# A change to a kernel

A Trainium2 kernel in raw Bass. Each change is traced through the code before it is run; then its result is given, and at the end why.

## The inputs

From the reference program:

~~~python
D_MODEL = 2048
BATCH = 1
SEQ = 256
DEPTH = 1
CHUNK = 64
MLSTM_HEADS = 8
MLSTM_WIDTH = D_MODEL
MLSTM_HEAD_DIM = MLSTM_WIDTH // MLSTM_HEADS
QK_CONV_WIDTH = 4
POOL_GROUPS = 4
POOL_WIDTH = D_MODEL // 2
POOL_GROUP_DIM = POOL_WIDTH // POOL_GROUPS
POOL_WINDOWS = (2, 4, 8, 16)
RMS_EPS = 1e-6
IN_SPLITS = (MLSTM_WIDTH, MLSTM_WIDTH, MLSTM_WIDTH, MLSTM_WIDTH, MLSTM_WIDTH,
             MLSTM_HEADS, MLSTM_HEADS, POOL_WIDTH, POOL_WIDTH, D_MODEL, D_MODEL)
IN_WIDTH = 5 * MLSTM_WIDTH + 2 * MLSTM_HEADS + 2 * POOL_WIDTH + 2 * D_MODEL
N_META = 16
D_MIX = D_MODEL
Q_BLOCK = 128
ROPE_THETA = 10000.0
A_HEADS = 8
A_QK_DIM = 64
A_V_DIM = 2 * A_QK_DIM
A_WIDTH = A_HEADS * A_V_DIM
B_HEADS = 8
B_Q_LORA = 512
B_KV_LORA = 256
B_NOPE = 128
B_ROPE = 64
B_V_DIM = 128
B_WIDTH = B_HEADS * B_V_DIM
A_Q_COLS = A_HEADS * 2 * A_QK_DIM
A_K_COLS = A_HEADS * 2 * A_QK_DIM
A_V_COLS = A_WIDTH
A_G_COLS = A_WIDTH
B_CQ_COLS = B_Q_LORA
B_CKV_COLS = B_KV_LORA
def setup_inputs(seed=0):
    out = dict(first_inputs(seed))
    for name, value in second_inputs(seed + 1).items():
        if name != "x":
            out[name + "_2"] = value
    return out
def setup_inputs(seed=0):
    import zlib
    import numpy as np
    out = dict(_drawn_inputs(seed))
    spreads = {}
    factors = {'mlstm_i_bias': 64.0,
     'qk_conv_b': 8.0,
     'mlstm_norm_w': 2.725,
     'attn_norm_w_2': 6.274,
     'diff_lambda_2': 2.871,
     'diff_subln_w_2': 32.357,
     'mla_q_norm_w_2': 8.0,
     'mla_kv_norm_w_2': 8.0,
     'final_norm_w_2': 8.195}
    for name, (base, spread) in spreads.items():
        noise = np.random.default_rng([zlib.crc32(name.encode()), seed]).standard_normal(out[name].shape)
        drawn = base * np.exp(spread * noise) if base else spread * noise
        out[name] = jnp.asarray(drawn.astype(out[name].dtype))
    for name, factor in factors.items():
        out[name] = (out[name] * factor).astype(out[name].dtype)
    return out
~~~

## The kernel

This version passes the check below. Parts that the changes do not touch are left out, as marked.

~~~python
import math
import numpy as np
import concourse.bass as bass
from concourse import mybir
F32 = mybir.dt.float32
F32R = mybir.dt.float32r
ACT = mybir.ActivationFunctionType
ALU = mybir.AluOpType
AX = mybir.AxisListType
P = 128
D = 2048
S = 256
# ... lines 13 to 15 left out
TOK = S // P
# ... lines 17 to 22 left out
COLS = 512
SLOT_KC = 2
SLOT = SLOT_KC * COLS
RING = 4
LEAD = 3
GROUP = KC // SLOT_KC
# ... lines 29 to 53 left out
FIRST, SLOTS = first_slots()
# ... lines 55 to 64 left out
    out, last = [], []
# ... lines 66 to 70 left out
        last = of
    return out
LAYOUTS = slot_layouts()
OUT_ORDER = (0, 2, 1, 3)
# ... lines 75 to 88 left out
SMALL, SMALL_W = packed((
# ... lines 90 to 94 left out
CONST, CONST_W = packed((
    ("ones", 128), ("dmask", S), ("inv", 64), ("rel", KEYS),
    ("slope", 8), ("cos", L2), ("sin", L2), ("rot", 128)))
def build_program(nc, ctx, x, meta, w_stream, w_gates, pool_w, small_in, const_in, post_w, final_w, out):
# ... lines 99 to 101 left out
    R_X, R_C, R_Y, R_Z, R_V, R_T = 51200, 86016, 118784, 152064, 168704, 185088
# ... lines 103 to 105 left out
    raw = [sb(f"raw{r}", [P, SLOT_KC, COLS], F32, r * KB4) for r in range(RING)]
    wh_at = [sb(f"wh{r}", [P, SLOT_W], F32R, RING * KB4 + r * 4 * SLOT_W) for r in range(RING)]
    wl_at = [sb(f"wl{r}", [P, SLOT_W], F32R, RING * KB4 + (RING + r) * 4 * SLOT_W) for r in range(RING)]
    def slot_view(slot, layout):
        first, pitch = layout
        return slot[:, first:first + SLOT_KC * pitch].rearrange("p (c n) -> p c n", n=pitch)[:, :, 0:COLS]
    xh = sb("xh", [P, KC * S + RAMP[KC]], F32R, R_X)
    xl = sb("xl", [P, KC * S + RAMP[KC]], F32R, R_X + 16640)
    def ramped(t):
        return lambda kc: t[:, kc * S + RAMP[kc]:(kc + 1) * S + RAMP[kc]]
    def headed(head, t):
        return lambda kc: head[:, kc, :] if kc < AT_HEAD else ramped(t)(kc)
# ... lines 118 to 121 left out
    def plain(t):
        return lambda kc: t[:, kc, :]
# ... lines 124 to 131 left out
    xn = sb("xn", [P, TOK, D], F32, R_Y)
    xsq = sb("xsq", [P, TOK, D], F32, R_C)
# ... lines 134 to 159 left out
    cqn = sb("cqn", [P, TOK, COLS], F32, R_T)
    sqs = sb("sqs", [P, COLS], F32, R_T + 4352)
    sqk = sb("sqk", [P, 2, L2], F32, R_T + 4352)
    diagk = sb("diagk", [P, L2], F32, R_T + 2 * 4352)
    stat = sb("stat", [P, 144], F32, T4)
    x2h = sb("x2h", [P, KC, L2], F32R, R_X)
    x2l = sb("x2l", [P, KC, L2], F32R, R_X + 17408)
    metan = sb("metan", [META, D], F32, R_V)
    metasq = sb("metasq", [META, D], F32, R_T)
# ... lines 169 to 176 left out
    qhalf = [qst[0], small[:, slice(*SMALL["lambda"])]]
# ... lines 178 to 198 left out
    yn = sb("yn", [P, TOK, D], F32, R_C)
    finalw = sb("finalw", [P, D], F32, R_C + 16384)
    yw = sb("yw", [P, COLS], F32, R_X)
    x1r = sb("x1r", [P, TOK, D], F32, R_Y)
    ps = nc.alloc_psum_tensor("ps", [P, 8, 512], F32)
    def sm(name, a=0, n=None):
        lo, hi = SMALL[name]
        return small[:, lo + a:lo + a + (n or hi - lo - a)]
    def cn(name, a=0, n=None, p=P):
        lo, hi = CONST[name]
        return const[0:p, lo + a:lo + a + (n or hi - lo - a)]
# ... lines 210 to 218 left out
    on = sb("on", [P, TOK, D], F32, R_Z)
    postw = sb("postw", [P, D], F32, R_T + 2 * 4352)
    xr = sb("xr", [P, TOK, D], F32, R_Y)
# ... lines 222 to 226 left out
    raw_in = [sem(f"raw_in{r}") for r in range(RING)]
# ... lines 228 to 230 left out
    s_tile = sem("first_tile_summed")
    psum_free = [sem("psum_free0"), sem("psum_free1")]
    def wait(eng, s, v):
        if not isinstance(v, int) or v > 0:
            eng.wait_ge(s, v)
    def group_numbers():
        at, outp = 0, {}
        for name, kinds, times in STAGES:
            outp[name] = at
            at += times * len(kinds)
# ... lines 241 to 252 stand in the diff
                if before:
                    before(k)
                if isinstance(n, int) and n + k == 0:
                    pe.wait_ge(s_first_low, 1)
                else:
                    wait(pe, split_done, n + k + 1)
            r = (ring + k) % RING
            layout = LAYOUTS[(n if like is None else like) + k]
            whr, wlr = slot_view(wh_at[r], layout), slot_view(wl_at[r], layout)
            def free(c, at):
                if k == 0 and c == 0:
                    for s, v, o in frees:
                        if o == at:
                            wait(pe, s, v)
            two = tokens and tokens.stop - tokens.start <= S
            js = range(1 if tiles else cols // P)
            by_columns = half and k in (0, kcs // SLOT_KC - 1)
            for c, j in [(c, j) for j in js for c in range(SLOT_KC)] if by_columns else [
                    (c, j) for c in range(SLOT_KC) for j in js]:
                kc = k * SLOT_KC + c
                if isinstance(n, int) and n + k == 0 and (c, j) == (1, 0):
                    pe.wait_ge(split_done, 1)
                a, z = kc == 0, kc == kcs - 1
# ... lines 276 to 286 stand in the diff
                    free(c, j)
                    pe.matmul(out_at(j), whr[:, c, f], hi(kc)[:, tokens], start=st, stop=False,
                              skip_group_check=True)
                    pe.matmul(out_at(j), whr[:, c, f], lo(kc)[:, tokens], start=False, stop=False,
                              skip_group_check=True)
                    last = pe.matmul(out_at(j), wlr[:, c, f], hi(kc)[:, tokens], start=False, stop=z,
# ... lines 293 to 299 stand in the diff
    def turned_chunk(c):
        bank = (4, 6, 2, 4)[c // 4] + c % 4 // 2
        return ps[:, bank, (c % 2) * S:(c % 2) * S + S]
    def half_bank(parity):
        return lambda j: ps[:, 2 * parity + j // 2, (j % 2) * S:(j % 2) * S + S]
    def whole_bank(first, width=COLS):
        return lambda m: ps[:, first + m, 0:width]
    def banks(parity):
        return ps[:, 2 * parity:2 * parity + 2, :].rearrange("p b (j s) -> p (b j) s", j=2)
    def turned_out(t):
        bank = TURNED_BANK[t]
# ... lines 311 to 349 left out
    pair = {name: sem("pair_" + name) for name in (
        "queries", "scores_d", "scores_m", "max_d", "exp_d", "mix", "max_m", "exp_m", "turned_d", "kept_d",
        "sums_d", "squares", "mean", "rstd", "scale", "normed_d", "turned_m", "kept_m",
# ... lines 353 to 355 left out
    s_out_gated, s_out_high, s_out_low, s_final_w_in, s_x1_back, s_y_summed, s_y_squares, s_y_mean, s_y_rstd, s_y_scaled = (
        sem("out_gated"), sem("out_high"), sem("out_low"), sem("final_w_in"), sem("x1_back"), sem("y_summed"),
        sem("y_squares"), sem("y_mean"), sem("y_rstd"), sem("y_scaled"))
# ... lines 359 to 363 left out
    def _(sp):
        sp.dma_start(small[:, 0:SMALL_FIRST], small_in[:, 0:SMALL_FIRST]).then_inc(s_small, 16)
        for n in range(RING):
            q = slice(n * COLS, (n + 1) * COLS)
# ... lines 368 to 373 left out
        with sp.Fori(1, SLOTS // RING) as i:
            for r in range(RING):
                sp.wait_ge(split_done, i * RING + (r - RING + 1))
                sp.dma_start(raw[r][:, :, :], w_stream[bass.ds(i * RING + r, 1), :, :, :].rearrange(
                    "o p c n -> p (o c) n")).then_inc(raw_in[r], 16)
        for n in range(SLOTS - SLOTS % RING, SLOTS):
            sp.wait_ge(split_done, n - RING + 1)
            sp.dma_start(raw[n % RING][:, :, :], w_stream[n]).then_inc(raw_in[n % RING], 16)
        for c in range(6):
            m, q = c // 3, slice((1 + c % 3) * COLS, (2 + c % 3) * COLS)
            sp.wait_ge(s_y_scaled, c + 1)
            sp.dma_start(out[m * P:(m + 1) * P, q], yn[:, m, q]).then_inc(s_out, 16)
# ... lines 386 to 388 left out
    def _(pe):
# ... lines 390 to 397 left out
        def warm(n, bank=0):
            for _ in range(n):
# ... lines 400 to 411 left out
        def groups(name, i, moving, token_kinds=(), before=None, before_tile=None):
            kinds = dict((a, b) for a, b, _ in STAGES)[name]
# ... lines 414 to 417 left out
            for j, kind in enumerate(kinds):
                by_token = kind in token_kinds
                pe_group(pe, FIRST[name] + i * per + off,
                         [(psum_free[j % 2], FIRST_G[name] // 2 + i * (len(kinds) // 2) + j // 2, 0)],
                         whole_bank(2 * (j % 2)) if by_token else half_bank(j % 2), moving[kind],
                         [slice(m * P, (m + 1) * P) for m in range(TOK)] if by_token else None, slice(0, S),
                         kcs=slots_of(kind) * SLOT_KC, like=FIRST[name] + one * per + off,
                         first_tile_early=name == "WO" and not in_loop and (i, j) == (1, 1),
                         before_tile=before_tile if name == "WO" and not in_loop and (i, j) == (1, 1) else None, before=before and (lambda k, j=j, kind=kind: before(j, kind, k)))
# ... lines 427 to 444 left out
        for kc in range(KC):
# ... lines 446 to 475 left out
        def turn_of(h):
# ... lines 477 to 526 left out
        def merging(i):
            groups("MG", i, {"ga": X if isinstance(i, int) else XM, "pa": Y, "gb": XM, "pb": Z},
                   before=lambda j, kind, k: projected(i, kind, k))
# ... lines 530 to 543 left out
        for i in range(2):
            groups("WO", i, {"wo": (plain(mh), plain(ml))}, token_kinds=("wo",),
                   before=lambda j, kind, k: merged_there(i, j, k), before_tile=x2_ahead)
# ... lines 547 to 580 left out
        pe_group(pe, n, [(psum_free[0], uses[0], 0)], whole_bank(0), X2, xtok, None, before=x2_there,
                 tile_order=[(k, [m]) for m in range(TOK) for k in range(2)] + [(k, range(TOK)) for k in range(2, GROUP)],
                 before_tile=x2_tile)
# ... lines 584 to 616 left out
        for stage in ("AK", "AV"):
            for j in range(2):
                pe_group(pe, FIRST[stage] + j * GROUP, both(), whole_bank(0, L2), X2, None, slice(0, L2), half=s_keys_half,
                         before=lambda k: second(stage, j, k))
                used(0, 1)
        for j in range(2):
            pe_group(pe, FIRST["AQ"] + j * GROUP, [(psum_free[j], uses[j], 0)], half_bank(j), X2, None,
                     slice(META, L2), before=lambda k: second("AQ", j, k))
            used(j)
        n = FIRST["UQ"]
        for j in range(3):
            pe_group(pe, n, [(psum_free[j], uses[j], 0)] if j < 2 else [(s_avn, 2, 0)], half_bank(j),
                     (plain(cqh), plain(cql)), None, slice(0, S), kcs=4, ring=n % RING)
# ... lines 630 to 632 left out
        n = FIRST["UKV"]
        for j in range(2):
            pe_group(pe, n, [(s_uk_kept, 1, 2)] if j else both(), lambda f: ps[:, UK_BANKS[j][f], 0:L2],
                     (plain(ckh), plain(ckl)), None, slice(0, L2), kcs=2, ring=n % RING)
# ... lines 637 to 644 left out
        for j in range(2):
            pe_group(pe, n, [(s_uk_kept, 3, 1)] if j else [(s_uk_kept, 2, 0), (s_rotation_used, 1, 2)],
                     whole_bank(UV_BANK[j]), (plain(ckh), plain(ckl)),
                     [slice(t * P, (t + 1) * P) for t in range(3)], None, kcs=2, ring=n % RING)
            n += 1
        def scores(p, odd):
            pe.wait_ge(pair["queries"], p * 4 + 4)
            for c in range(2):
                for t, (lo, w) in enumerate(((0, K0), (K0, L2))):
                    last = pe.matmul(ps[:, 2 + c, lo:lo + w], qhalf[c][:, t * P:(t + 1) * P],
                                     ak[:, bass.ds(p, 1), 0:w].rearrange("p o s -> p (o s)"), start=True, stop=True)
            last.then_inc(pair["scores_d"], 1)
            for t, (lo, w) in enumerate(((0, K0), (K0, L2))):
                pe.matmul(ps[:, 4, lo:lo + w], qst[1][:, t * P:(t + 1) * P],
                          kn[:, bass.ds(p, 1), 0:w].rearrange("p o s -> p (o s)"), start=True, stop=False)
                last = pe.matmul(ps[:, 4, lo:lo + w], qrot[odd][:, t * P:(t + 1) * P], kpe[:, 0:w],
                                 start=False, stop=True)
            last.then_inc(pair["scores_m"], 1)
        def turned(w, s):
            for at, lo in ((0, 0), (P, K0), (2 * P, K0 + P)):
                turn(ps[:, 5, at:at + P], w[:, lo:lo + P])
            for at, lo in ((0, P), (P, K0 + 2 * P)):
                last = turn(ps[0:META, 6, at:at + P], w[:, lo:lo + META])
# ... lines 668 to 675 left out
        def turn_gated(t):
# ... lines 677 to 685 left out
            for c in range(4):
                for m in range(TOK):
                    last = turn(turned_out(t)[:, c, m * P:(m + 1) * P],
                                gates[:, 4 * OUT_ORDER[t] + c, m * P:(m + 1) * P])
# ... lines 690 to 721 left out
        def gate_group(q):
            pe_group(pe, FIRST["G"] + q * GROUP, [(s_gsum, q, 0)] if not isinstance(q, int) or q else [],
                     whole_bank(0), X2, xtok, None, ring=FIRST["G"] % RING, like=FIRST["G"] + GROUP,
                     before=lambda k: attention(q, k))
# ... lines 726 to 728 left out
        with pe.Fori(1, 3) as q:
            gate_group(q)
        gate_group(3)
        for j in range(4):
            def out_there(k):
                if j == 0:
                    if k < 2:
                        quarter(H, k, 0)
                    if ("w2", k) in TURNED_AT:
                        turn_gated(TURNED_AT.index(("w2", k)))
# ... lines 739 to 745 stand in the diff
            if name in breaks:
                breaks[name]()
                prev = None
            end = FIRST[STAGES[at + 1][0]] if at + 1 < len(STAGES) and STAGES[at + 1][0] in breaks else SLOTS
            per = sum(map(slots_of, kinds))
            n0 = FIRST[name]
            def body(i, prev):
                off = 0
                for j, kind in enumerate(kinds):
                    here = n0 + i * per + off
                    for k in range(slots_of(kind)):
# ... lines 757 to 762 left out
                        if not isinstance(i, int) or here + k + LEAD < end:
                            like = n0 + (i if isinstance(i, int) else 1) * per + off + k + LEAD
                            split(here + k + LEAD, (n0 + off + k + LEAD) % RING, LAYOUTS[like])
# ... lines 766 to 784 left out
    def _(act):
        def drain():
            act.drain()
        def split(n, r, layout):
            act.wait_ge(raw_in[r], 16 * slot_turn(n, r) + 16)
            wait(act, slots_done, n - RING + 1)
            act.activation(slot_view(wh_at[r], layout), raw[r][:, :, :], ACT.Copy).then_inc(wh_done, 1)
        act.sem_inc(s_head_kept, 1)
        act.dma_start(xn[:, 1, 0:COLS], x[P:2 * P, 0:COLS]).then_inc(s_x[0], 16)
        def x_squares(m, h):
            q = slice(h * 1024, h * 1024 + 1024)
            act.wait_ge(s_x[2 * h + 1], 2 * 16)
            act.activation(xsq[:, m, q], xn[:, m, q], ACT.Square, scale=D ** -0.5,
                           accum_out=stat[:, 4 + 2 * m + h:5 + 2 * m + h])
            act.drain().then_inc(s_x_squares, 1)
        def high_parts(hi, b, name, s, halves=(0, 1)):
            for p in (2 * b + half for half in halves):
                for c in (2 * p, 2 * p + 1):
                    last = act.activation(hi(c), turned_chunk(c), ACT.Copy,
                                          scale=sm(name, c, 1))
                last.then_inc(s, 1)
        def x_high_parts(b, halves=(0, 1)):
            act.wait_ge(s_x_turned, b + 1)
            high_parts(ramped(xh), b, "norm_pre", s_x_high, halves)
# ... lines 809 to 818 left out
        def out_squares(q, m):
            act.activation(work[1][:, 0:2, :].rearrange("p a s -> p (a s)"), ps[:, 2 * (q % 2) + m, :], ACT.Square,
                           accum_out=stat[:, 12 + 4 * m + q:13 + 4 * m + q])
            act.drain()
        def y_squares(q, m):
            act.wait_ge(s_y_summed, 2 * q + m + 1)
            act.activation(sqs[:, :], yn[:, m, q * COLS:(q + 1) * COLS], ACT.Square, scale=D ** -0.5,
                           accum_out=stat[:, 12 + 4 * m + q:13 + 4 * m + q])
            act.drain().then_inc(s_y_squares, 1)
        def evac(kind, k, i, j, done):
            if kind == "qk":
                q = i * 2 + j
                if k == 1:
# ... lines 832 to 835 left out
                    for jj in range(4):
                        last = act.activation(
                            work[0][:, jj, :], work[1][:, jj, :], ACT.Identity,
                            bias=small[:, bass.ds(SMALL["conv_b"][0] + q * 4 + jj, 1)],
                            scale=small[:, bass.ds(SMALL["conv_w"][0] + q * 16 + 4 * jj + 3, 1)])
# ... lines 841 to 844 left out
            if kind == "v" and k == 0:
                act.wait_ge(slots_done, done)
                q = i * 2 + j
                for m in range(TOK):
                    last = act.activation(
                        vn[:, m, 2 * q * VW:2 * (q + 1) * VW].rearrange("p (h d) -> p h d", h=2)[:, :, 0:HD],
                        ps[:, 2 * j + m, :].rearrange("p (h d) -> p h d", h=2), ACT.Copy,
                        scale=stat[:, 2 + m:3 + m])
# ... lines 853 to 874 left out
            if kind == "ckv" and k == 0:
                act.wait_ge(slots_done, done)
                act.wait_ge(s_ckv_kept, 1)
                act.activation(sqk[:, :, :], ckvf[:, 0:2, :], ACT.Square).then_inc(s_cks, 1)
# ... lines 879 to 920 left out
        def quarter(p, k, odd, late):
# ... lines 922 to 929 left out
            if k == 0:
                if first >= 1 and not late:
                    act.wait_ge(pair["scale"], p)
                    for m in range(TOK):
                        act.activation(oall[:, bass.ds(p - 1, 1), m * P:(m + 1) * P].rearrange("p o s -> p (o s)"),
                                       ps[:, 7, m * P:(m + 1) * P], ACT.Copy,
                                       scale=stat[:, b1 + 24 + m:b1 + 25 + m])
# ... lines 937 to 939 left out
                    for m in range(TOK):
                        act.activation(oall[:, bass.ds(p + H - 1, 1), m * P:(m + 1) * P].rearrange("p o s -> p (o s)"),
                                       ps[:, 6, m * P:(m + 1) * P], ACT.Copy,
                                       scale=stat[:, b1 + 32 + m:b1 + 33 + m])
                    act.drain().then_inc(pair["normed_m"], 1)
                if here and late:
                    act.wait_ge(pair["max_d"], p + 1)
                    exps([(sbd[:, c, lo:lo + w], stat[:, b + 4 + 2 * t + c:b + 5 + 2 * t + c],
                           stat[:, b + 8 + 2 * t + c:b + 9 + 2 * t + c], 0.125)
                          for t, (lo, w) in enumerate(((0, K0), (K0, L2))) for c in range(2)], p, pair["exp_d"])
            if k == 2 and here and late:
                act.wait_ge(pair["max_m"], p + 1)
                exps([(pm[odd][:, lo:lo + w], stat[:, b + 28 + t:b + 29 + t], stat[:, b + 30 + t:b + 31 + t],
                       MLA_SCALE) for t, (lo, w) in enumerate(((0, K0), (K0, L2)))], p, pair["exp_m"])
# ... lines 954 to 957 left out
            if k == 3 and here and not late:
                act.wait_ge(pair["sums_d"], p + 1)
                for m in range(TOK):
                    act.activation(ond[:, m, :], ps[:, 7, m * P:(m + 1) * P], ACT.Square,
                                   scale=stat[:, b + 12 + 2 * m:b + 13 + 2 * m],
                                   accum_out=stat[:, b + 18 + m:b + 19 + m])
                act.drain().then_inc(pair["squares"], 1)
                keep(pair["kept_m"], pair["turned_m"])
        def attend(kind, k, i, j):
# ... lines 967 to 976 left out
            if kind == "wo" and i == 0 and j == 0 and k == 4:
                act.wait_ge(s_meta, 16)
                act.wait_ge(s_merged, 4)
                act.activation(metasq[:, :], metan[:, :], ACT.Square, accum_out=stat[0:META, 24:25])
# ... lines 981 to 991 left out
            if kind == "v" and i == 1 and j == 0 and k == 2:
# ... lines 993 to 996 left out
                act.activation(rows[:, 1, :], rows[:, 1, :], ACT.Exp, scale=-1.0)
                drain()
                act.activation(rows[:, 1, :], rows[:, 1, :], ACT.Ln, bias=1.0).then_inc(s_gate_log, 1)
            if kind == "v" and i == 1 and j == 0 and k == 5:
                act.wait_ge(s_gate_scanned, 1)
                act.activation(rows[:, 2, :], rows[:, 2, :], ACT.Exp, scale=-1.0).then_inc(s_gate_bound, 1)
# ... lines 1003 to 1023 left out
        def head_squares(h):
            act.wait_ge(s_head_denominator, h + 1)
            for m in range(TOK):
                act.activation(hn[:, m, :], ps[:, 6 + m, 0:HD], ACT.Square,
                               scale=stat[:, 2 + m:3 + m], accum_out=stat[:, 4 + m:5 + m])
            act.drain().then_inc(s_head_squares, 1)
        def x1_squares(c):
            m, q = c // 2, slice(c % 2 * 1024, c % 2 * 1024 + 1024)
            act.wait_ge(s_x1, 4 * (c % 2) + m + 3)
            act.activation(work[0][:, :, :].rearrange("p a s -> p (a s)"), xr[:, m, q], ACT.Square,
                           scale=D ** -0.5, accum_out=stat[:, 44 + c:45 + c])
# ... lines 1035 to 1038 left out
        def between():
            n = FIRST["CKQ"]
            act.wait_ge(s_tile, 1)
            out_squares(3, 0)
            act.drain().then_inc(s_out_squares, 1)
            for t in range(LEAD):
                split(n + t, (n + t) % RING, LAYOUTS[n + t])
# ... lines 1046 to 1053 left out
        def x2_first_high(m):
            act.wait_ge(s_x2_turned, m + 1)
            t = slice(m * P, (m + 1) * P)
            for c in range(4):
                last = act.activation(x2h[:, c, META:L2][:, t], turned_chunk(c)[:, t], ACT.Copy,
                                      scale=sm("attn_norm", c, 1))
                if c % 2:
                    last.then_inc(s_x2_high, 1)
        def attend_late(kind, k, i, j):
            if kind == "g":
                quarter(i * 2 + k // 4, k % 4, k // 4, True)
            if kind == "w2" and i == 0 and j == 0 and k < 2:
                quarter(H, k, 0, True)
            if kind == "g" and isinstance(i, int) and i == 3 or kind == "w2" and i == 0 and j == 0:
                for turn, b in enumerate(OUT_ORDER):
                    if (kind, k) == TURNED_AT[turn]:
                        act.wait_ge(s_out_turned, turn + 1)
# ... lines 1071 to 1078 stand in the diff
            act.activation(yn[:, m, q], yn[:, m, q], ACT.Copy, scale=stat[:, 22 + m:23 + m]).then_inc(s_y_scaled_too, 1)
            act.wait_ge(s_y_scaled_too, m + 1)
            act.dma_start(out[m * P:(m + 1) * P, q], yn[:, m, q]).then_inc(s_out, 16)
    @block.vector
    def _(dve):
        tt, ts, stt = dve.tensor_tensor, dve.tensor_scalar, dve.scalar_tensor_tensor
        def drain():
            dve.drain()
        def split(n, r, layout):
            dve.wait_ge(wh_done, n + 1)
            tt(slot_view(wl_at[r], layout), raw[r][:, :, :], slot_view(wh_at[r], layout).bitcast(F32),
               ALU.subtract).then_inc(split_done, 1)
        dve.sem_inc(s_y, 1)
        def low_parts(lo, hi, b, name, s_high, s, halves=(0, 1), ahead=0):
            for p in (2 * b + half for half in halves):
                dve.wait_ge(s_high, p + 1 + ahead)
                for c in (2 * p, 2 * p + 1):
                    last = stt(out=lo(c), in0=turned_chunk(c), scalar=sm(name, c, 1),
                               in1=hi(c).bitcast(F32), op0=ALU.mult, op1=ALU.subtract)
                last.then_inc(s, 1)
        def x_mean():
            dve.wait_ge(s_x_squares, 4)
            for m in range(TOK):
                ts(stat[:, m:m + 1], stat[:, 4 + 2 * m:5 + 2 * m], stat[:, 5 + 2 * m:6 + 2 * m], EPS,
                   ALU.add, ALU.add).then_inc(s_x_mean, 1)
        def r0_diagonal():
            dve.wait_ge(s_rstd, TOK)
            for m in range(TOK):
                ts(diag0[:, m * P:(m + 1) * P], ident, stat[:, 2 + m:3 + m], None, ALU.mult)
            dve.drain().then_inc(s_r0_diagonal, 1)
        def x_low_parts(b, halves=(0, 1)):
            low_parts(ramped(xl), ramped(xh), b, "norm_pre", s_x_high, s_x_low, halves)
# ... lines 1111 to 1121 left out
        def split_high_low(hi, lo, src, s):
            dve.tensor_copy(hi, src)
            drain()
            tt(lo, src, hi.bitcast(F32), ALU.subtract).then_inc(s, 1)
        def y_sum(q, m):
            c = slice(q * COLS, (q + 1) * COLS)
            tt(yn[:, m, c], ps[:, 2 * (1 - q % 2) + m, :], x1r[:, m, c], ALU.add).then_inc(s_y_summed, 1)
        def evac(kind, k, i, j, done):
            if kind == "qk":
# ... lines 1131 to 1138 left out
                if k in (2, 3, 4):
# ... lines 1140 to 1142 left out
                    for jj in range(4):
                        stt(out=work[0][:, jj, sh:S], in0=work[1][:, jj, 0:S - sh],
                                   scalar=small[:, bass.ds(SMALL["conv_w"][0] + q * 16 + 4 * jj + 3 - sh, 1)],
                                   in1=work[0][:, jj, sh:S], op0=ALU.mult, op1=ALU.add)
# ... lines 1147 to 1173 left out
            if kind == "u":
                u = upad
                if k == 0:
# ... lines 1177 to 1180 left out
                    tt(wa[:, :, 1:], u[:, :, 1:], u[:, :, :-1], ALU.add)
                    drain()
                if k == 1:
                    tt(wb[:, 2 - 2 * i:, 3:], wa[:, 2 - 2 * i:, 3:], wa[:, 2 - 2 * i:, 1:-2], ALU.add)
                    drain()
                if k == 2 and i == 1:
                    tt(wa[:, :, 7:], wb[:, :, 7:], wb[:, :, 3:-4], ALU.add)
                    drain()
                    tt(wb[:, 2:, 15:], wa[:, 2:, 15:], wa[:, 2:, 7:-8], ALU.add)
                    drain()
                if k == 3:
                    for gg, win in enumerate((wa, wb)):
                        f = slice(2 * gg, 2 * gg + 2)
# ... lines 1194 to 1238 left out
            if kind == "wo" and k == 1:
# ... lines 1240 to 1243 left out
                tt(on[:, :, c], ps[:, 2 * j:2 * j + 2, :],
                   postw[:, c].unsqueeze(1).to_broadcast([P, TOK, COLS]), ALU.mult).then_inc(psum_free[j], 1)
            if kind == "cq":
                if k == 3:
                    dve.wait_ge(s_cqs, 1)
                    ts(stat[:, 36:38], stat[:, 36:38], 1.0 / COLS, EPS, ALU.mult, ALU.add).then_inc(s_cqm, 1)
# ... lines 1250 to 1275 left out
            if kind == "w2" and k == 3:
                q = i * 2 + j
                dve.wait_ge(s_y_squares, 2 * q + 2)
# ... lines 1279 to 1286 left out
        def gates_scaled(i):
            dve.wait_ge(slots_done, FIRST["G"] + (i + 1) * GROUP)
# ... lines 1289 to 1309 left out
        def quarter(p, k, odd, late):
# ... lines 1311 to 1314 left out
            if k == 0 and not late:
                if first >= 1:
                    dve.wait_ge(pair["rstd"], p)
                    stt(out=stat[:, b1 + 24:b1 + 26], in0=stat[:, b1 + 12:b1 + 16].rearrange("p (t c) -> p t c", c=2)[:, :, 0],
                        scalar=0.8, in1=stat[:, b1 + 22:b1 + 24], op0=ALU.mult, op1=ALU.mult).then_inc(pair["scale"], 1)
                if here:
# ... lines 1321 to 1328 left out
                    ts(stat[:, b + 4:b + 8], stat[:, b:b + 4], -0.125, None, ALU.mult).then_inc(pair["max_d"], 1)
# ... lines 1330 to 1342 left out
            if k == 1 and late:
                if here:
# ... lines 1345 to 1351 left out
                    ts(stat[:, b + 28:b + 30], stat[:, b + 26:b + 28], -MLA_SCALE, None, ALU.mult).then_inc(
                        pair["max_m"], 1)
            if k == 3 and here and not late:
# ... lines 1355 to 1357 left out
                ts(stat[:, b + 20:b + 22], stat[:, b + 18:b + 20], 1.0 / P, EPS, ALU.mult, ALU.add).then_inc(
                    pair["mean"], 1)
        def attend(kind, k, i, j):
# ... lines 1361 to 1391 left out
            if kind == "wo" and j == 0:
                if i == 0 and k == 6:
                    dve.wait_ge(s_meta_squares, 1)
                    ts(stat[0:META, 24:25], stat[0:META, 24:25], 1.0 / D, EPS, ALU.mult, ALU.add).then_inc(s_meta_mean, 1)
                if i == 1 and k == 0:
                    dve.wait_ge(s_meta_rstd, 1)
                    ts(metan[:, :], metan[:, :], stat[0:META, 25:26], None, ALU.mult).then_inc(s_meta_normed, 1)
# ... lines 1399 to 1406 left out
            if kind == "ak" and j == 0 and k == 1:
# ... lines 1408 to 1411 left out
                dve.tensor_reduce(stat[:, 40:42], lt, AX.X, ALU.add).then_inc(s_l1, 1)
# ... lines 1413 to 1417 left out
            if kind == "ak" and j == 0 and k == 3:
                dve.wait_ge(s_cksum, 1)
                ts(stat[:, 30:33], ps[:, 5, 0:3], 1.0 / S, EPS, ALU.mult, ALU.add).then_inc(s_ckm, 1)
# ... lines 1421 to 1440 left out
            if kind == "av" and j == 0 and k == 5:
# ... lines 1442 to 1446 left out
                tt(kpe[:, :], kpe[:, :], f, ALU.add).then_inc(s_kpe, 1)
# ... lines 1448 to 1463 left out
            if kind == "uk" and j == 1 and k == 0:
# ... lines 1465 to 1470 left out
                tt(qp[:, :, :], qp[:, :, :], work[2][:, :, :], ALU.add).then_inc(s_qp, 1)
# ... lines 1472 to 1487 left out
            if kind == "v" and i == 1 and j == 0 and k == 3:
# ... lines 1489 to 1495 left out
                dve.tensor_tensor_scan(rows[:, 3, :], rows[:, 5, :], rows[:, 2, :], 0.0, ALU.add, ALU.add)
# ... lines 1497 to 1499 left out
                dve.tensor_tensor_scan(rows[:, 1, :], rows[:, 5, :], rows[:, 4, :], 0.0, ALU.add, ALU.max)
                drain()
                tt(rows[:, 2, :], rows[:, 3, :], rows[:, 1, :], ALU.add)
                ts(rows[:, 0, :], rows[:, 1, :], -1.0, None, ALU.mult)
# ... lines 1504 to 1508 left out
            if kind in ("o", "z"):
                h = i * 2 + j
                if k == 1:
                    dve.wait_ge(s_head_scores, h + 1)
                    dve.wait_ge(s_bound_in, h * 16 + 16)
                    for st in range(TOK):
                        w = S - st * P
                        stt(out=darg[:, st * S:st * S + w], in0=mrow[:, st * P:S],
                            scalar=stat[:, bass.ds(h + 32 + 8 * st, 1)], in1=cn("dmask", 0, w),
                            op0=ALU.add, op1=ALU.min)
# ... lines 1519 to 1532 left out
        def head_divided(h, k):
# ... lines 1534 to 1542 left out
            if k == 5:
                dve.wait_ge(s_head_squares, h + 1)
                ts(stat[:, 6:8], stat[:, 4:6], 1.0 / HD, EPS, ALU.mult, ALU.add).then_inc(s_head_mean, 1)
            if k == 6:
# ... lines 1547 to 1549 left out
                for m in range(TOK):
                    ts(hn[:, m, :], ps[:, 6 + m, 0:HD], stat[:, 10 + m:11 + m], None, ALU.mult)
# ... lines 1552 to 1563 left out
        def x1_rows(m, pieces):
            dve.wait_ge(s_out_rstd, m + 1)
            for q in pieces:
                c = slice(q * COLS, (q + 1) * COLS)
                stt(out=xr[:, m, c], in0=on[:, m, c], scalar=stat[:, 22 + m:23 + m], in1=xr[:, m, c],
                    op0=ALU.mult, op1=ALU.add).then_inc(s_x1, 1)
        def between():
            c3 = slice(3 * COLS, D)
            def mean(m):
                dve.wait_ge(s_out_squares, 4 + m)
                ts(stat[:, 20 + m:21 + m], stat[:, 15 + 4 * m:16 + 4 * m], 1.0 / D, stat[:, 34 + m:35 + m], ALU.mult,
                   ALU.add).then_inc(s_out_mean, 1)
# ... lines 1576 to 1580 left out
            def x2_first_low(m):
                t = slice(m * P, (m + 1) * P)
# ... lines 1583 to 1589 left out
            n = FIRST["CKQ"]
            dve.wait_ge(s_x_again, 16)
            dve.wait_ge(s_out_squares, 3)
            for m in range(TOK):
                dve.tensor_reduce(stat[:, 34 + m:35 + m], stat[:, 12 + 4 * m:15 + 4 * m], AX.X, ALU.add)
            drain()
            ts(stat[:, 34:36], stat[:, 34:36], 1.0 / D, EPS, ALU.mult, ALU.add)
# ... lines 1597 to 1599 left out
            split(n, n % RING, LAYOUTS[n])
            split(n + 1, (n + 1) % RING, LAYOUTS[n + 1])
# ... lines 1602 to 1609 left out
            split(n + 2, (n + 2) % RING, LAYOUTS[n + 2])
# ... lines 1611 to 1620 left out
                for turn in range(2):
                    if (kind, k) == GATED_AT[turn]:
                        out_gated(turn)
                if (kind, k) == ("w2", 1):
                    gate(3)
                    out_gated(3)
        run(dve, split, evac, attend, attend_late, {"CKQ": between})
        dve.wait_ge(s_y_squares, 6)
        for m in range(TOK):
            dve.tensor_reduce(stat[:, 26 + m:27 + m], stat[:, 12 + 4 * m:15 + 4 * m], AX.X, ALU.add)
# ... lines 1631 to 1647 stand in the diff
                ts(yn[:, m, c], yw[:, :] if q == 3 else yn[:, m, c], stat[:, 22 + m:23 + m], None,
                   ALU.mult).then_inc(s_y_scaled, 1)
    @block.gpsimd
    def _(pool):
        pool.memset(vn[:, :, :].rearrange("p m (h d) -> p m h d", h=H)[:, :, :, HD:VW], 1.0).then_inc(s_set, 1)
        half = sm("half", 0, 2)
        pool.wait_ge(s_small_rest, 16)
        for m in range(TOK):
            pool.wait_ge(s_x_mean, m + 1)
            pool.tensor_tensor(stat[:, 2 + m:3 + m], stat[:, m:m + 1], half[:, 0:1], ALU.pow).then_inc(s_rstd, 1)
# ... lines 1658 to 1661 left out
        def rstd(h):
            pool.wait_ge(s_head_mean, h + 1)
            pool.tensor_tensor(stat[:, 8:10], stat[:, 6:8], half, ALU.pow).then_inc(s_head_rstd, 1)
        def set_heads(hi, lo, s):
            pool.tensor_copy(hi[:, :, :], climbing(xh))
            pool.tensor_copy(lo[:, :, :], climbing(xl))
# ... lines 1668 to 1688 left out
        pool.wait_ge(slots_done, FIRST["WO"])
# ... lines 1690 to 1694 left out
        pool.tensor_tensor(stat[0:META, 25:26], stat[0:META, 24:25], sm("half", 0, 1)[0:META, :], ALU.pow).then_inc(s_meta_rstd, 1)
        for m in range(TOK):
            pool.wait_ge(s_out_mean, m + 1)
            pool.tensor_tensor(stat[:, 22 + m:23 + m], stat[:, 20 + m:21 + m], half[:, 0:1], ALU.pow).then_inc(s_out_rstd, 1)
# ... lines 1699 to 1701 left out
        pool.tensor_tensor(stat[:, 28:30], stat[:, 26:28], half, ALU.pow).then_inc(s_x1_rstd, 1)
# ... lines 1703 to 1707 left out
        const3 = sm("half", 0, 3)
        pool.wait_ge(s_cqm, 1)
        pool.tensor_tensor(stat[:, 38:40], stat[:, 36:38], half, ALU.pow).then_inc(s_cqr, 1)
        pool.wait_ge(s_ckm, 1)
        pool.tensor_tensor(stat[:, 33:36], stat[:, 30:33], const3, ALU.pow).then_inc(s_ckr, 1)
        def set_queries(p):
# ... lines 1714 to 1716 left out
            for b in range(2):
                r = slice(64 * b, 64 * b + 64)
# ... lines 1719 to 1721 left out
        def set_rotated(t, odd):
            r = slice(64 * odd, 64 * odd + 64)
# ... lines 1724 to 1726 left out
        def pair_rstd(p, odd):
            b = 64 + 40 * odd
            pool.wait_ge(pair["mean"], p + 1)
            pool.tensor_tensor(stat[:, b + 22:b + 24], stat[:, b + 20:b + 22], half, ALU.pow).then_inc(pair["rstd"], 1)
# ... lines 1731 to 1754 left out
        pool.dma_start(finalw[:, :], final_w).then_inc(s_final_w_in, 16)
        pair_rstd(H - 1, 1)
        pool.wait_ge(pair["sums_m"], H)
        pool.dma_start(x1r[:, :, :], x1_dram).then_inc(s_x1_back, 16)
        for m in range(TOK):
            pool.wait_ge(s_y_mean, m + 1)
            pool.tensor_tensor(stat[:, 22 + m:23 + m], stat[:, 20 + m:21 + m], half[:, 0:1], ALU.pow).then_inc(s_y_rstd, 1)
def small_array(v):
    a = np.zeros((P, SMALL_W), np.float32)
    def put(name, m):
        lo, hi = SMALL[name]
        a[:m.shape[0], lo:hi] = m
# ... lines 1767 to 1778 left out
    put("half", np.full((P, 4), -0.5))
# ... lines 1780 to 1786 left out
def const_array():
    a = np.zeros((P, CONST_W), np.float32)
    def put(name, m):
        lo, hi = CONST[name]
# ... lines 1791 to 1803 left out
    half = 32
# ... lines 1805 to 1815 left out
def stream_array(v):
# ... lines 1817 to 1821 left out
    q, k, vv, o, z, _, _, u, zb, ga, gb = (groups(w_in[:, a:b]) if b - a >= COLS else None
# ... lines 1823 to 1868 left out
~~~

## The check

Each version is built for the chip and then run in the instruction-level simulator with its race detector on. The run must end, and the outputs must be finite and agree with the reference within bounds. A version can fail by a data race, a semaphore race, a deadlock, NaN or inf, wrong values, a read of memory that it has not written, or a refusal by the build. The simulator fills memory that was never written with NaN and refuses most reads of bytes that still belong to an earlier tile. The race detector takes semaphore waits and drains, with what follows from them, as order. Queue order serves between TensorE's matmuls and transposes, except in the row-tile case below; on another engine it does not order a compute instruction's write after an earlier compute instruction's read, whatever the distance. It also counts as data races, when nothing orders them, two engines on one PSUM bank and 32-partition quadrant, reads included; two matmuls from different row tiles of one tiling mode into one bank and quadrant; and two Pool instructions in which different Q7 cores both read or both write the same 16 partitions, the cores being counted from each operand's start partition. A wait on an engine's compute instruction covers its earlier compute instructions. Most reads of SBUF or PSUM bytes last written under another tensor's name are refused, padding included.

## Change 1, to the kernel above

~~~diff
--- before.py
+++ after.py
@@ -241,12 +241,15 @@
         return outp
     FIRST_G = group_numbers()
     def pe_group(pe, n, frees, out_at, moving, tiles, tokens, ring=0, kcs=KC, cols=COLS, before=None,
-                 chunk=lambda kc: kc, first_tile_early=False, like=None, half=None, tile_order=None, before_tile=None):
+                 chunk=lambda kc: kc, first_tile_early=False, like=None, half=None, last_halves=False, tile_order=None, before_tile=None):
         hi, lo = moving
         steps = [(k, range(len(tiles)) if tiles else [0]) for k in range(kcs // SLOT_KC)]
         if first_tile_early:
             steps = steps[:-RING] + [(k, [m]) for m in range(len(tiles)) for k, _ in steps[-RING:]]
-        for k, turn_of in tile_order or steps:
+        last_steps = []
+        if last_halves:
+            steps, last_steps = steps[:-RING], [(k, [1], slice(h * S, h * S + S)) for h in range(2) for k, _ in steps[-RING:]]
+        for k, turn_of, part in [(k, turn_of, slice(0, cols)) for k, turn_of in tile_order or steps] + last_steps:
             if before_tile and len(turn_of) == 1:
                 before_tile(k, turn_of[0])
             if turn_of[0] == 0:
@@ -276,11 +279,14 @@
                 kc = chunk(kc)
                 if tiles:
                     for m in turn_of:
-                        o, t = out_at(m), tiles[m]
+                        t = tiles[m]
                         free(c, m)
-                        pe.matmul(o, hi(kc)[:, t], whr[:, c, 0:cols], start=a, stop=False)
-                        pe.matmul(o, hi(kc)[:, t], wlr[:, c, 0:cols], start=False, stop=False)
-                        last = pe.matmul(o, lo(kc)[:, t], whr[:, c, 0:cols], start=False, stop=z)
+                        halves = last_halves and m == 1
+                        for w in [w for w in (slice(0, S), slice(S, cols)) if w.start >= part.start and w.stop <= part.stop] if halves else [part]:
+                            o = ps[:, 1 if w.start == 0 else 4, 0:S] if halves else out_at(m)
+                            pe.matmul(o, hi(kc)[:, t], whr[:, c, w], start=a, stop=False)
+                            pe.matmul(o, hi(kc)[:, t], wlr[:, c, w], start=False, stop=False)
+                            last = pe.matmul(o, lo(kc)[:, t], whr[:, c, w], start=False, stop=z)
                 else:
                     f = slice(j * P, (j + 1) * P)
                     st = a and (j % 2 == 0 or not two)
@@ -293,7 +299,7 @@
                                      skip_group_check=True)
                     if by_columns and k > 0 and (c, j) == (SLOT_KC - 1, 1):
                         last.then_inc(half, 1)
-            if not tiles or turn_of[-1] == len(tiles) - 1:
+            if not tiles or turn_of[-1] == len(tiles) - 1 and part.stop == cols:
                 last.then_inc(slots_done, 1)
             elif first_tile_early and k == kcs // SLOT_KC - 1:
                 last.then_inc(s_tile, 1)
@@ -739,7 +745,7 @@
                     pe.wait_ge(s_out_low, k // 2 + 1)
             pe_group(pe, FIRST["W2"] + j * GROUP, [(s_y_summed, 2 * (j - 1), 0)] if j >= 2 else [(s_gsum, 4, 0) if j else (pair["max_m"], H, 0)],
                      whole_bank(2 * (1 - j % 2)), (plain(oh), plain(ol)), [slice(0, P), slice(P, S)], None,
-                     ring=FIRST["W2"] % RING, before=out_there, first_tile_early=j == 3, chunk=lambda kc: OUT_ORDER[kc // 4] * 4 + kc % 4)
+                     ring=FIRST["W2"] % RING, before=out_there, first_tile_early=j == 3, last_halves=j == 3, chunk=lambda kc: OUT_ORDER[kc // 4] * 4 + kc % 4)
     def run(eng, split, evac, attend, attend_late, breaks):
         prev = None
         for at, (name, kinds, times) in enumerate(STAGES):
@@ -1071,8 +1077,17 @@
                         act.activation(oh[:, 4 * b:4 * b + 4, :], turned_out(turn), ACT.Copy,
                                        scale=sm("subln") if b < 2 else 1.0).then_inc(s_out_high, 1)
         run(act, split, evac, attend, attend_late, {"CKQ": between})
+        def half_squares(h):
+            act.wait_ge(s_y_summed, 2 * 3 + 2 + h)
+            act.activation(sqs[:, h * S:h * S + S], yn[:, 1, 3 * COLS + h * S:3 * COLS + h * S + S], ACT.Square, scale=D ** -0.5,
+                           accum_out=stat[:, 30 + h:31 + h])
+            act.drain().then_inc(s_y_squares, 1)
         for m in range(TOK):
-            y_squares(3, m)
+            if m == 0:
+                y_squares(3, m)
+            else:
+                half_squares(0)
+                half_squares(1)
             act.wait_ge(s_y_rstd, m + 1)
             act.wait_ge(s_y_weighted, 3)
             q = slice(0, COLS)
@@ -1631,17 +1646,28 @@
         drain()
         ts(stat[:, 26:28], stat[:, 26:28], EPS, None, ALU.add)
         drain()
+        def weighted_half(h):
+            c = slice(3 * COLS + h * S, 3 * COLS + h * S + S)
+            tt(yn[:, 1, c], ps[:, 4 if h else 1, 0:S], x1r[:, 1, c], ALU.add).then_inc(s_y_summed, 1)
+            drain()
+            tt(yw[:, h * S:h * S + S], yn[:, 1, c], finalw[:, c], ALU.mult)
         for m in range(TOK):
             if m == 0:
                 dve.wait_ge(s_tile, 2)
+                y_sum(3, m)
+                drain()
+                tt(yw[:, :], yn[:, m, 3 * COLS:D], finalw[:, 3 * COLS:D], ALU.mult)
             else:
+                dve.wait_ge(s_tile, 3)
+                weighted_half(0)
+                dve.wait_ge(s_y_squares, 2 * 3 + 2)
+                ts(stat[:, 27:28], stat[:, 27:28], stat[:, 30:31], None, ALU.add)
+                drain()
                 dve.wait_ge(slots_done, SLOTS)
-            y_sum(3, m)
-            drain()
-            tt(yw[:, :], yn[:, m, 3 * COLS:D], finalw[:, 3 * COLS:D], ALU.mult)
-            dve.wait_ge(s_y_squares, 2 * 3 + m + 1)
-            ts(stat[:, 20 + m:21 + m], stat[:, 15 + 4 * m:16 + 4 * m], stat[:, 26 + m:27 + m], None,
-               ALU.add).then_inc(s_y_mean, 1)
+                weighted_half(1)
+            dve.wait_ge(s_y_squares, 2 * 3 + 1 + 2 * m)
+            q = 31 if m else 15
+            ts(stat[:, 20 + m:21 + m], stat[:, q:q + 1], stat[:, 26 + m:27 + m], None, ALU.add).then_inc(s_y_mean, 1)
             dve.wait_ge(s_y_rstd, m + 1)
             for q in range(1, 4):
                 c = slice(q * COLS, (q + 1) * COLS)
~~~

### Trace

1. Hunks in order.
- `pe_group` gains `last_halves`, and each step becomes a triple with `part`. The last four tile-1 steps are split by columns.
- The token-tile matmuls take width `w`. Tile 1 of a halved group goes to bank 1 cols 0:256 and bank 4 cols 0:256.
- `slots_done` also requires `part.stop == cols`; otherwise `s_tile` may be incremented.
- W2 passes `last_halves=j == 3`.
- ACT tail: `half_squares(h)` touches `sqs`, `yn`, `stat[:, 30+h]`, `s_y_summed` and `s_y_squares`.
- DVE tail: `weighted_half(h)` touches banks 1 and 4, `yn` and `yw`. `stat[:, 27]` is updated, and the mean reads column 31 for m=1.

2. Step lists. The j=3 group has 16 chunks, so k runs 0..7. After `first_tile_early` the list is (0..3, both), (4..7, [0]), (4..7, [1]). The tuple assignment evaluates its right side with the old `steps`, so `steps[:-RING]` drops the four tile-1 steps and `last_steps` takes k=4..7, first with slice(0,256), then with slice(256,512). For every other group `last_steps` is empty and `part` is slice(0, cols), so widths and increments are unchanged there.

3. Does every product occur once?
- k=0, c=0, m=0: bank 0, full width.
- k=0, c=0, m=1: both halves pass the filter. Columns 0:256 go to bank 1 and 256:512 to bank 4, each with `start=a` true.
- k=1..3 are the same with start false.
- k=5, [0] writes bank 0 only.
- k=5, [1], h=0 admits only w=0:256. With h=1 it admits only 256:512.
- k=7, c=1 gives `stop=z` in each bank separately.

`a` and `z` are taken before `chunk(kc)`, so the order map does not disturb them. The two open groups lie in different banks, so per the Trainium skill's PSUM page one start cannot clear the other's written bits. A 256-wide F32R moving operand also occurs in the `half_bank` groups.

4. Slots. h=1 rereads weight slots k=4..7 after h=0. Could they be overwritten? `slots_done` rises on k=0..3 (part.stop 512), reaching SLOTS-4. The split of slot SLOTS-1 waits for `n - RING + 1` = SLOTS-4, so all last slots get filled. No slot follows them, hence the second reading is safe and there is no cycle. The `split_done` waits sit under `turn_of[0] == 0` and ran in the [0] passes.

5. `s_tile`. WO (1,1) gives 1. In W2 j=3, k=7 [0] gives 2, and k=7 [1] h=0 has stop 256 ≠ 512, so the `elif` gives 3. h=1 gives `slots_done` four times, up to SLOTS. DVE waits 2, then 3, then `slots_done` SLOTS. ACT's wait for 1 is unaffected. All increments come from PE, whose matmuls complete in order.

6. Bank 1 free at j=3? `free` at m=0 waits `s_y_summed` ≥ 4, both sums of q=1, which read banks 0 and 1. Closed for tile 1 as well, since it follows on PE.

7. Bank 4 has no wait of its own. Who used it last? The MLA scores write `ps[:, 4, ...]`, and `turned_out(t)` may lie there (`TURNED_BANK` is not printed).
- The scores' DVE maximum is covered by `(pair["max_m"], H, 0)` at j=0.
- The exponentials name `pm` in SBUF, and their source is in left-out lines. Their weights must be turned before the outputs that feed W2.
- The turned outputs are read by ACT (`s_out_high`), then by DVE, signalled by `s_out_low`. PE waits `s_out_low, k // 2 + 1`, which is 4 at k=6 or 7, in `out_there`. Its guard is `if j == 0:`, and all four quarters of `oh`/`ol` are consumed by the j=0 group.
- G uses banks 0 and 1; W2 j=0..2 use 2/3, 0/1, 2/3.

No printed line touches bank 4 after j=0, so PE's write at j=3 is ordered.

8. Collisions in the tail. `y_sum(3, 0)` reads bank 0 after `s_tile` 2, while PE writes bank 1 and then 4. `weighted_half(0)` reads bank 1 after `s_tile` 3, while PE writes bank 4 only. `weighted_half(1)` reads bank 4 after SLOTS. No shared bank.

9. Counts for sums and squares. `s_y_summed`: 6 from the run, then 7 (m=0), 8, 9. ACT waits 7, then `2*3+2+h` = 8 and 9. `s_y_squares`: 6, then 7, 8, 9. DVE waits 7 for m=0, 8 before updating column 27, and 9 from `2*3 + 1 + 2*m`. ACT's m=0 tail needs `s_y_rstd` 1, which follows from 7, so no circle forms.

10. Statistics. Column 27 holds quarters 0..2 plus EPS; adding column 30 and then column 31 gives the full mean, since both halves carry `scale=D ** -0.5`. For m=0, q=15 matches `15 + 4*0`. In-place column 27 is drained before its use as a scalar, and the m=0 mean reads 26. Columns 30:33 previously held the ckv means, read by Pool for `s_ckr` well before. The pair statistics start at 64, and the head bounds at 32. No printed later use overlaps.

11. `yw` reuse. At m=0 the scaling reads `yw[:, :]`; at m=1 `weighted_half(0)` writes `yw[:, 0:256]`. Queue order does not order this write, but the `drain()` inside `weighted_half` stands between them. The second half has its own drain. The later read of both halves follows `s_y_rstd` 2, reached through `s_y_mean`, whose DVE increment covers the earlier `yw` writes.

12. `yn` and `sqs`. ACT reads each yn half after its sum. DVE overwrites yn quarter 3 only after `s_y_rstd` 2, behind `s_y_squares` 9. `sqs` writes are separated by ACT drains, in disjoint halves. Names are unchanged, and `finalw` and `x1r` were already used for earlier quarters. The name `q` is rebound by the following `for q`, after its use.

13. Every printed suspicion closes. The riskiest new access is PE's write to bank 4 at j=3, closed by `pe.wait_ge(s_out_low, k // 2 + 1)` in j=0. The residual risk is an unseen use of bank 4 or of stat columns 30 and 31. The forecast is that the version passes.

Verdict before the run: it passes the check (chance of passing: 88 in 100).

### Result

The version passed the check.

## Why change 1 passed

A near version failed with a data race:

~~~text
PsumBankConflict: PSUM bank conflict (core 0): DVE READ(ps) and the earlier PE WRITE(ps) both use PSUM bank 1, partitions 0-31, and nothing orders them: the earlier instruction is PE instruction #10267 and engine DVE is only synchronized with PE instructions through #10256.
Prior Instruction I-8800 :  PE Matmult out=[dt.float32@ps_set+768:[[4096, 128], [1, 256]]] in=[dt.float32r@wl3_60_set+768:[[1088, 128], [1, 256]], dt.float32r@oh_135_set+1920:[[4096, 128], [1, 128]]] start_tensor_calc=False stop_tensor_calc=False tile_size=(128, 128) tile_position=(0, 0) 
[cut]
~~~

From that version to this one:

~~~diff
--- before.py
+++ after.py
@@ -280,11 +280,12 @@
                 if tiles:
                     for m in turn_of:
-                        o, t = out_at(m), tiles[m]
+                        t = tiles[m]
                         free(c, m)
-                        o = o[:, part]
-                        pe.matmul(o, hi(kc)[:, t], whr[:, c, part], start=a, stop=False)
-                        pe.matmul(o, hi(kc)[:, t], wlr[:, c, part], start=False, stop=False)
-                        last = pe.matmul(o, lo(kc)[:, t], whr[:, c, part], start=False,
-                                         stop=z and part.stop == cols)
+                        halves = last_halves and m == 1
+                        for w in [w for w in (slice(0, S), slice(S, cols)) if w.start >= part.start and w.stop <= part.stop] if halves else [part]:
+                            o = ps[:, 1 if w.start == 0 else 4, 0:S] if halves else out_at(m)
+                            pe.matmul(o, hi(kc)[:, t], whr[:, c, w], start=a, stop=False)
+                            pe.matmul(o, hi(kc)[:, t], wlr[:, c, w], start=False, stop=False)
+                            last = pe.matmul(o, lo(kc)[:, t], whr[:, c, w], start=False, stop=z)
                 else:
                     f = slice(j * P, (j + 1) * P)
@@ -1648,5 +1649,5 @@
         def weighted_half(h):
             c = slice(3 * COLS + h * S, 3 * COLS + h * S + S)
-            tt(yn[:, 1, c], ps[:, 1, h * S:h * S + S], x1r[:, 1, c], ALU.add).then_inc(s_y_summed, 1)
+            tt(yn[:, 1, c], ps[:, 4 if h else 1, 0:S], x1r[:, 1, c], ALU.add).then_inc(s_y_summed, 1)
             drain()
             tt(yw[:, h * S:h * S + S], yn[:, 1, c], finalw[:, c], ALU.mult)
~~~

The place most likely to break is the overlap between the vector engine's sum of the first half and PE's matmuls for the second half. `weighted_half(0)` starts after `dve.wait_ge(s_tile, 3)`. PE then still has the `h=1` steps to run, and `slots_done` has not reached SLOTS.

The near version kept both halves in bank 1. Its message names a PE write at `ps_set+768`, which is bank 1, column 256, with `oh` at +1920. That is chunk 7 of tile 1, so kc=11, k=5, c=1. DVE was synchronized only through #10256. The write, #10267, is the eleventh matmul after that, which matches the second matmul of k=5, c=1 in the `h=1` pass. The DVE read was most likely the half-0 sum. Its columns are disjoint from the write, but they share a bank and quadrant. The stated check counts this as a race, and the Trainium skill's PSUM page reports collisions at disjoint columns too.

Here `o = ps[:, 1 if w.start == 0 else 4, 0:S]` sends the second half to bank 4, and `ps[:, 4 if h else 1, 0:S]` reads it there. While `weighted_half(0)` reads bank 1, PE writes only bank 4. The half-1 read waits for `slots_done` SLOTS. The old use of bank 4 ends before j=3: the turned outputs are consumed by j=0, behind the `s_out_low` wait.

The trace in hindsight. The forecast was right. Step 8 decided it, with the counts of step 5: `s_tile` 3 falls between the two halves and the banks differ. The near version's message confirms that this overlap is where the danger lies. Step 7 rested partly on left-out lines, namely `TURNED_BANK` and the source of the exponentials. Step 10 rested on unseen uses of stat columns 30 and 31. The pass settles both doubts for the simulator; a run on the chip is not run.

To carry over. When a PSUM result is split so that one half is read while matmuls still fill the other, check that the halves lie in different banks, since disjoint columns of one bank and quadrant still collide. Then check that the earlier users of the newly taken bank are waited for.
